# A change to a kernel

A Trainium2 kernel in raw Bass. Each change is traced through the code before it is run; then its result is given, and at the end why.

## The inputs

From the reference program:

~~~python
D_MODEL = 1024
BATCH = 1
SEQ = 1024
DEPTH = 1
CHUNK = 64
MIX_WIDTH = D_MODEL
ATTN_WIDTH = MIX_WIDTH // 2
SSM_WIDTH = MIX_WIDTH - ATTN_WIDTH
HEAD_DIM = 64
N_HEADS = ATTN_WIDTH // HEAD_DIM
Q_BLOCK = 128
SSM_GROUP = 16
N_SSM_GROUPS = SSM_WIDTH // SSM_GROUP
SSM_STATE = 64
DT_MIN = 1e-3
DT_MAX = 1e-1
IN_WIDTH = 3 * ATTN_WIDTH + N_HEADS + SSM_WIDTH
N_EXPERTS = 32
TOP_K = 4
D_FF = D_MODEL
SWIGLU_LIMIT = 7.0
SWIGLU_ALPHA = 1.702
MOE_BLOCK = 128
PLE_DIM = 256
NORM_EPS = 1e-5
kernel_name = "hymba_s5_fox_moe_ple_encoder"
~~~

The reference program's inputs, by name, type and shape:

~~~text
x: float32 [1, 1024, 1024]
p: float32 [1, 1, 1024, 256]
norm_mix_g: float32 [1, 1024]
w_in: float32 [1, 1024, 2056]
b_f: float32 [1, 8]
lam_re: float32 [1, 32, 64]
lam_im: float32 [1, 32, 64]
log_dt: float32 [1, 32]
b_re: float32 [1, 32, 64, 16]
b_im: float32 [1, 32, 64, 16]
c_re: float32 [1, 32, 16, 64]
c_im: float32 [1, 32, 16, 64]
d_skip: float32 [1, 512]
w_glu: float32 [1, 512, 512]
b_glu: float32 [1, 512]
attn_out_g: float32 [1, 512]
ssm_out_g: float32 [1, 512]
w_out: float32 [1, 1024, 1024]
norm_ffn_g: float32 [1, 1024]
w_router: float32 [1, 1024, 32]
b_router: float32 [1, 32]
w_gu: float32 [1, 32, 1024, 2048]
b_gu: float32 [1, 32, 2048]
w_dn: float32 [1, 32, 1024, 1024]
b_dn: float32 [1, 32, 1024]
norm_ple_g: float32 [1, 1024]
w_ple_gate: float32 [1, 1024, 1024]
w_ple_proj: float32 [1, 256, 1024]
norm_final_g: float32 [1024]
~~~

## The kernel

This version passes the check below. Parts that the changes do not touch are left out, as marked.

~~~python
from contextlib import ExitStack
import math
import numpy as np
import concourse.bass as bass
from concourse import mybir
ALU = mybir.AluOpType
ACT = mybir.ActivationFunctionType
F32 = mybir.dt.float32
BF16 = mybir.dt.bfloat16
I32 = mybir.dt.int32
U32 = mybir.dt.uint32
AX_X = mybir.AxisListType.X
AX_XY = mybir.AxisListType.XY
P = 128
D = 1024
T = 1024
KT = D // P
HEADS, DH = 8, 64
QT = T // P
CH = 8
NCH = T // CH
SSW = 512
SC = 16
NG = SSW // SC
GP = NG // 2
NB = 4
GB = GP // NB
E = 32
TOPK = 4
W = 256
FT = 8
WIDTHS = (96, 108, 112, 120, 128, 232, 64, 200, 192, 168, 144, 136)
WMAX = max(WIDTHS)
SPLITS = -(-T // WMAX)
def runs_of(kind):
    last = [c for c in range(len(WIDTHS)) if c + 1 == len(WIDTHS) or kind(WIDTHS[c + 1]) != kind(WIDTHS[c])]
    return [(kind(WIDTHS[c]), c) for c in last]
TURNED = (112, 120, 128, 108) + tuple(w for w in WIDTHS if w > P)
def store_kind(w):
    return ("groups" if w <= 96 else "turned" if w in TURNED else "rows", -(-w // 32))
def turn_kind(w):
    return -(-w // 32) if w in TURNED else 0
GR = 32
ND = 4
DQ = D // ND
NGR = -(-WIDTHS[0] // GR)
NW = len(WIDTHS)
MAXPASS = E + (T * TOPK - E) // WMAX + NW - 1
ROWS = T * TOPK
EPS = 1e-5
FAR = 1e30
O_GMIX, O_GSSM, O_BGLU = 0, 8, 12
O_LR, O_LI, O_LDT = 16, 32, 48
O_BR, O_BI, O_CR, O_CI = 64, 320, 576, 832
O_GATT = 1088
O_GFFN = 1092
N_SMALL = 1100
O_ID, O_TRI, O_IOTA, O_PIDX, O_TID, O_QD, O_MA = 0, 128, 256, 384, 385, 393, 394
N_CONST = 522
PROJ = ([("u", t) for t in range(8)] + [("v", t) for t in range(8)] + [("f", n) for n in range(2)]
        + [("k", m, n) for m in range(4) for n in range(2)] + [("q", m, n) for m in range(4) for n in range(2)])
PIECES = [(k, b) for b in range(NB) for k in ("prep", "state", "out")]
PIECE_AFTER = {}
OUT_BANK = [0] * (NB - 1) + [6]
_n = 0
for _i, _u in enumerate(PROJ):
    if _u[0] in "vkq":
        _n += 1
        if _n % 2 == 0:
            PIECE_AFTER[_i] = PIECES[_n // 2 - 1]
WO_BANK = [0, 2, 4] + [2 * (w % 2) for w in range(3, 16)]
TILES = [(p, i) for p in range(HEADS // 2) for i in (0, 7, 1, 6, 2, 5, 3, 4)]
NT = len(TILES)
AHEAD = 3
UNITS = [sum(1 + (i >= 4) for _, i in TILES[:s]) for s in range(NT + 1)]
def turn_groups(i):
    return [(0, 0), (1, 0)] if i < 4 else [(0, 0), (0, 1), (1, 1), (1, 0)]
def build(nc, x_cm, x_tm, pT, small, consts, b_f, d_skipT, b_router, gains, w_in, w_glu, w_out,
          w_router, w_router_q, w_gu, w_dn, b_exp, b_gu, b_dn, w_ple_gate, w_ple_proj, out, hs, ys, cum):
    with ExitStack() as ctx:
        sem = {}
        def S(name):
            if name not in sem:
                sem[name] = ctx.enter_context(nc.semaphore(name))
            return sem[name]
        base = (nc.sbuf_base + 127) // 128 * 128
        R_Q = base
        R_H = R_Q + 32768
        R_K = R_H + 32768
        R_V = R_K + 32768
        R_PT = R_V + 16640
        R_U = R_PT + 18432
        R_S = R_U + 16384
        R_C = R_S + 48640
        cursor = [R_C]
        def at(name, shape, dt, offset):
            return nc.alloc_sbuf_tensor_at(name, shape, dt, offset=offset)
        def sb(name, shape, dt=F32):
            size = int(np.prod(shape[1:])) * (2 if dt == BF16 else 4)
            t = at(name, shape, dt, cursor[0])
            cursor[0] += (size + 31) // 32 * 32
            return t
        ps = ctx.enter_context(nc.psum_tensor("ps", [P, 8, 512], F32))
        cst = sb("cst", [P, O_MA])
        par = sb("par", [P, N_SMALL])
        ident = cst[:, O_ID:O_ID + P]
        tri = cst[:, O_TRI:O_TRI + P]
        iota32 = cst[:, O_IOTA:O_IOTA + 32]
# ... lines 109 to 155 left out
        kA = at("kA", [P, HEADS // 2, T], F32, R_K)
        vA = at("vA", [P, QT, 512], F32, R_V)
        cumb = at("cumb", [P, 2, 2, T], F32, R_K + 16384)
        sc01 = at("sc01", [P, 2, 2, T], F32, R_Q)
        sc23 = at("sc23", [P, 2, 2, T], F32, R_H + 16384)
        probT = at("probT", [P, 2, 2, QT, P], F32, R_PT)
        attnT = at("attnT", [P, 4, T], F32, R_H)
        u = at("u", [P, NG, CH, SC], F32, R_U)
# ... lines 164 to 223 left out
        CW = (NW * 33 * 4 + 31) // 32 * 32
# ... lines 225 to 232 left out
        cbase = at("cbase", [P, NW, 33], F32, R_S + 24768)
        assert 5 * CW <= 8192 and 24768 + CW <= 26912 and 46080 + CW <= 48192
        slf = at("slf", [P, 32], F32, o); o += 128
        fold = at("fold", [P, 3, 32], F32, R_S + 48192)
# ... lines 237 to 239 left out
        before = at("before", [1, 32], F32, R_V + 33920)
# ... lines 241 to 278 left out
        assert o <= R_C
        def scores_of(s):
            return sc01[:, s % 2] if s % 4 < 2 else sc23[:, s % 2]
        def quarter_rows(t, a_):
            return hs[ND * P * t:ND * P * t + ND * P, :].rearrange("(r j a) d -> a j r d", r=4, a=ND)[a_]
        def turn_32(v, dst, src):
            return v.transpose(dst.rearrange("p c (r j) -> p r c j", r=4), src.rearrange("p (r c i) -> p r c i", r=4, i=32))
        block = ctx.enter_context(nc.Block())
        @block.sync
        def _(sp):
# ... lines 289 to 299 left out
            def toeplitz(b):
                sp.wait_ge(S("kd_ready"), b + 1)
                for t in range(CH):
                    sp.dma_start(toep[SC * t:SC * t + SC, :, SC * t:P], ksb[:, :, 0:P - SC * t]).then_inc(S("tp_ld"), 16)
# ... lines 304 to 308 left out
            def cum_rows(p):
                sp.dma_start(cumb[:, p % 2, :, :], cum[2 * p:2 * p + 2, :].unsqueeze(0).to_broadcast([P, 2, T])).then_inc(S(f"cb_ld{p % 2}"), 16)
# ... lines 311 to 314 left out
            cum_rows(1)
            sp.wait_ge(S("sy_mm"), NB)
            sp.dma_start(wglu[:, :, :], w_glu).then_inc(S("glu_ld"), 16)
            for p in (2, 3):
                sp.wait_ge(S("low_ready"), 2 * UNITS[8 * (p - 1)])
                cum_rows(p)
            sp.wait_ge(S("gel_out"), 8)
            for r in range(4):
                for a_ in range(4):
                    sp.dma_start(gx[32 * a_:32 * a_ + 32, r, :, :], gtm[32 * r:32 * r + 32, a_, :, :]).then_inc(S("gx_ld"), 16)
            sp.wait_ge(S("tr_mm"), 2 * UNITS[NT])
            sp.dma_start(x1[:, :, :], x_tm).then_inc(S("out_ld"), 16)
            sp.dma_start(gffn[:, :], gains[:, 0:D]).then_inc(S("glu_ld"), 16)
# ... lines 328 to 343 left out
            def gu_chunk(e, f):
                sp.dma_start(wg[:, f], w_gu[bass.ds(e, 1), f].rearrange("o p k g m -> (o p) k g m")).then_inc(S(f"in_ld{f}"), 16)
# ... lines 346 to 356 left out
            def wait_at(name, value):
                sp.wait_ge(S(name), value)
                sp.sem_inc(S("passed"), 1)
            def table(b):
                e = sp.value_load(passrow[0:1, bass.ds(4 * b, 1)], min_val=0, max_val=E - 1)
                return e
            def dn_chunk(e, j):
                sp.dma_start(wd[:, 2 * j:2 * j + 2], w_dn[bass.ds(e, 1), j].rearrange("o p f m -> (o p) f m")).then_inc(S(f"dn_ld{j}"), 16)
# ... lines 365 to 392 left out
        def _(pool):
            g = nc.gpsimd
            chain = [0]
            def link(ins):
                chain[0] += 1
                ins.then_inc(S("pool_chain"), 1)
                pool.wait_ge(S("pool_chain"), chain[0])
# ... lines 400 to 417 left out
            def bc(a, n):
                return a.unsqueeze(2).to_broadcast([P, GB, n, SC])
            def bt(a, n):
                return a.unsqueeze(3).to_broadcast([P, GB, n, SC])
            pool.wait_ge(S("coef_ready"), 1)
            for b in range(NB):
# ... lines 424 to 465 left out
                pool.wait_ge(S("xi_ready"), b + 1)
            pool.wait_ge(S("sy_evac"), NB)
            gel_f = gel[:, :, :, :].rearrange("p g t c -> p (g t c)")
            u_f = u[:, :, :, :].rearrange("p g t c -> p (g t c)")
            def gelu_in(q):
                c = slice(512 * q, 512 * q + 512)
                link(g.tensor_tensor(gel_f[:, c], u_f[:, c], u_f[:, c], ALU.mult))
                link(g.tensor_scalar(gel_f[:, c], gel_f[:, c], 0.044715, 1.0, ALU.mult, ALU.add))
                g.tensor_tensor(gel_f[:, c], gel_f[:, c], u_f[:, c], ALU.mult).then_inc(S("gel_in"), 1)
            def gelu_out(q):
                c = slice(512 * q, 512 * q + 512)
                gs = slice(4 * q, 4 * q + 4)
                pool.wait_ge(S("gel_th"), q + 1)
                link(g.tensor_scalar(gel_f[:, c], gel_f[:, c], 1.0, 0.5, ALU.add, ALU.mult))
                g.tensor_tensor(gtm[:, q // 2, :, 64 * (q % 2):64 * (q % 2) + 64].rearrange("p t (g c) -> p g t c", c=SC), gel[:, gs, :, :], u[:, gs, :, :], ALU.mult).then_inc(S("gel_out"), 1)
            def head_squares(p):
                pool.wait_ge(S("at_evac"), 8 * p + 8)
                for n in range(2):
                    c = slice(512 * n, 512 * n + 512)
# ... lines 485 to 496 left out
            for s in range(NT):
                _, i = TILES[s]
                pool.wait_ge(S("rd_ready"), s + 1)
                for a_ in range(2):
                    rows = scores_of(s)[:, a_, 0:(i + 1) * P]
                    g.tensor_scalar(rows, rows, rden[:, s % 4, a_:a_ + 1], 1.0, ALU.mult, ALU.mult).then_inc(S("pn_ready"), 1)
                if s % 2 == 0 and s < 16:
                    gelu_in(s // 2)
                if 17 <= s < 25:
                    gelu_out(s - 17)
                if s >= 11 and s % 8 == 3:
                    head_squares(s // 8 - 1)
            head_squares(3)
            def gather(half, rows, groups=4):
                for r in range(groups):
                    g.indirect_dma_start(xg[:, half, DQ * r:DQ * r + DQ], None, hs[:, :], bass.IndirectOffsetOnAxis(ap=rows[:, r, half:half + 1], axis=0)
                                         ).then_inc(S(f"rows{half}_ld"), 16)
# ... lines 514 to 530 left out
            def wait_at(name, value):
                pool.wait_ge(S(name), value)
                pool.sem_inc(S("passed"), 1)
            def gather_pass(b, ahead):
                n_then = pool.value_load(passrow[0:1, bass.ds(4 * b + 4 * ahead + 2, 1)], min_val=0, max_val=W)
                wait_at("xt_evac", b + ahead)
                g.tensor_copy(rowc[:, :, :], rowq[:, :, bass.ds(2 * b + 2 * ahead, 2)]).then_inc(S("rowc_ready"), 1)
                wait_at("rowc_ready", b + ahead)
                gather(0, rowc)
                with pool.If(n_then > P):
                    gather(1, rowc)
                with pool.Else():
                    for r in range(4):
                        pool.dma_start(xg[32 * r:32 * r + 32, 1, 0:32], b_router[32 * r:32 * r + 32, :]).then_inc(S("rows1_ld"), 16)
# ... lines 545 to 583 left out
        def _(act):
# ... lines 585 to 594 left out
            def piece(kind, b):
                if kind == "prep":
                    act.wait_ge(S("ut_mm"), b + 1)
                    a.activation(ugT[:, :, :], ps[:, 0:2, :].rearrange("p b (s j) -> p (b s) j", j=NCH), ACT.Copy).then_inc(S("ut_evac"), 1)
                    act.wait_ge(S("bt_mm"), b + 1)
                    a.activation(bm_r[:, :, :], ps[:, 6, :].rearrange("p (s j) -> p s j", j=P), ACT.Copy)
                    a.activation(bm_i[:, :, :], ps[:, 7, :].rearrange("p (s j) -> p s j", j=P), ACT.Copy).then_inc(S("bt_evac"), 1)
                    act.wait_ge(S("kk_mm"), b + 1)
                    for gp in range(GB):
                        ins = a.activation(ksb[:, 2 * gp:2 * gp + 2, :], ps[32 * gp:32 * gp + SC, 0:2, 0:P], ACT.Copy)
                    ins.then_inc(S("k_evac"), 1)
                if kind == "out":
                    act.wait_ge(S("sy_mm"), b + 1)
                    for s in range(2):
                        g0 = 2 * b * GB
                        ins = a.activation(u[:, g0 + s:g0 + 2 * GB:2].rearrange("p g t c -> p g (t c)"), ps[:, OUT_BANK[b] + s, :].rearrange("p (g n) -> p g n", g=GB), ACT.Copy)
                    ins.then_inc(S("sy_evac"), 1)
            def s5_angles():
                act.wait_ge(S("par_ld"), 16)
                act.wait_ge(S("small_ld"), 80)
                a.activation(cf[:, 0, :], par[:, O_LDT:O_LDT + GP], ACT.Exp).then_inc(S("angle_step"), 1)
                act.wait_ge(S("angle_step"), 2)
                a.activation(cf[:, 2, :], cf[:, 1, :], ACT.Exp)
                a.activation(cf[:, 3, :], cf[:, 1, :], ACT.Exp, scale=float(CH))
                a.activation(cf[:, 6, :], cf[:, 4, :], ACT.Sin)
                a.activation(cf[:, 7, :], cf[:, 5, :], ACT.Sin).then_inc(S("angle_step"), 1)
            for i, un in enumerate(PROJ):
# ... lines 622 to 629 left out
                        s5_angles()
                elif un[0] == "v":
                    a.activation(vA[:, un[1], :], ps[:, bank, :], ACT.Copy,
                                 scale=rtok[:, 8 + un[1]:9 + un[1]]).then_inc(S("pj_evac"), 1)
                elif un[0] == "f":
                    if un[1] == 1:
                        act.wait_ge(S("lf_in"), 1)
                        a.activation(azf[:, :], azf[:, :], ACT.Exp, scale=-1.0).then_inc(S("act_chain"), 1)
                        act.wait_ge(S("act_chain"), 1)
                        a.activation(azf[:, :], azf[:, :], ACT.Ln, bias=1.0).then_inc(S("lf_out"), 1)
                if i in PIECE_AFTER and i < len(PROJ) - 1:
                    piece(*PIECE_AFTER[i])
            def exp(s):
                _, i = TILES[s]
                for a_ in range(2):
                    act.wait_ge(S("low_ready"), 2 * UNITS[s + 1] - 1 + a_)
                    rows = scores_of(s)[:, a_, 0:(i + 1) * P]
                    a.activation(rows, rows, ACT.Exp, bias=low[:, s % 4, a_:a_ + 1], scale=-1.0,
                                 accum_out=den[:, s % 4, a_:a_ + 1]).then_inc(S("exp_done"), 1)
            def turned_first(s):
                _, i = TILES[s]
                if s >= 2:
                    act.wait_ge(S("pv_mm"), s - 1)
                for j, (a_, c) in enumerate(turn_groups(i)):
                    if j % 2 == 0:
                        n = min(4, i + 1 - 4 * c)
                        act.wait_ge(S("tr_mm"), 2 * UNITS[s] + j + 1)
                        a.activation(probT[:, s % 2, a_, 4 * c:4 * c + n, :], ps[:, 4, 0:n * P].rearrange("p (k q) -> p k q", q=P),
                                     ACT.Copy).then_inc(S("ta_evac"), 1)
            exp(0)
            piece("out", NB - 1)
            for s in range(1, AHEAD):
                exp(s)
            for s in range(NT):
                turned_first(s)
                if s + AHEAD < NT:
                    exp(s + AHEAD)
                if s % 2 == 0 and 2 <= s < 18:
                    q = s // 2 - 1
                    act.wait_ge(S("gel_in"), q + 1)
                    c = gel[:, 4 * q:4 * q + 4, :, :].rearrange("p g t c -> p (g t c)")
                    a.activation(c, c, ACT.Tanh, scale=math.sqrt(2 / math.pi)).then_inc(S("gel_th"), 1)
            for n in range(8):
                co, hf = n // 2, n % 2
                act.wait_ge(S("gl_mm"), n + 1)
                a.activation(sgl[:, n % 2, :], ps[:, 4 + n % 2, :], ACT.Sigmoid, bias=par[:, O_BGLU + co:O_BGLU + co + 1]).then_inc(S("gl_sig"), 1)
                act.wait_ge(S("gl_out"), n + 1)
                a.activation(sqs[:, co, hf * 512:hf * 512 + 512], osg[:, n % 2, :], ACT.Square)
                a.activation(ssmT[:, co, hf * 512:hf * 512 + 512], osg[:, n % 2, :], ACT.Copy,
                             scale=par[:, O_GSSM + co:O_GSSM + co + 1]).then_inc(S("ssm_ready"), 1)
            act.wait_ge(S("sm_ready"), 1)
            a.activation(rss[:, :], rss[:, :], ACT.Sqrt).then_inc(S("sd_ready"), 1)
            def ffn_norm(t):
                act.wait_ge(S("x1_ready"), t + 1)
                a.activation(hn[:, t, :], x1[:, t, :], ACT.Square, accum_out=ssum[:, t:t + 1]).then_inc(S("row_sq"), 1)
                act.wait_ge(S("row_ms"), t + 1)
                a.activation(ssum[:, t:t + 1], ssum[:, t:t + 1], ACT.Sqrt).then_inc(S("row_sd"), 1)
# ... lines 687 to 700 left out
            a.activation(ssum[:, 7:8], ssum[:, 7:8], ACT.Sqrt).then_inc(S("row_sd"), 1)
            a.activation(selq[:, :, :, :], ident.rearrange("p (r j) -> p r j", r=4).unsqueeze(2).to_broadcast([P, 4, ND, 32]), ACT.Copy).then_inc(S("selq_ready"), 1)
            act.wait_ge(S("top_ready"), 1)
            a.activation(ex4[:, :, :], ex4[:, :, :], ACT.Exp).then_inc(S("ge_ready"), 1)
# ... lines 705 to 707 left out
            act.wait_ge(S("hs_st"), 16 * 6)
            def gates_in(half, part):
                t = 4 * half + part
                for k in range(TOPK):
                    ins = a.activation(gsp[:, k, t, :], oh[:, t, k, :], ACT.Copy, scale=gates[:, t, k:k + 1])
                if part == 3:
                    ins.then_inc(S("gs_ready"), 1)
            def gates_turned(half):
                act.wait_ge(S("cnt_mm"), 3 + half)
                a.activation(gdT[:, half, :], ps[:, 7, half * P:half * P + P], ACT.Copy).then_inc(S("ht_evac"), 1)
            def bias_out(r):
                for j in range(4):
                    act.wait_ge(S("wo_mm"), 17 + 4 * r + j)
                    a.activation(x1[:, 4 * (r // 2) + j, 512 * (r % 2):512 * (r % 2) + 512], ps[:, 2 + j, :], ACT.Copy).then_inc(S("wo_evac"), 1)
            def tokens_in(q):
                act.wait_ge(S("hot_ready"), q + 1)
                for t in (2 * q, 2 * q + 1):
                    c = ohc[:, TOPK * t:TOPK * t + TOPK, :].rearrange("p k c -> p (k c)")
                    a.activation(c, c, ACT.Copy, scale=tid[:, t:t + 1]).then_inc(S("tok_ready"), 1)
            for part in range(4):
                gates_in(0, part)
            gates_turned(0)
            gates_in(1, 0)
            act.wait_ge(S("hs_st"), 16 * 8)
            bias_out(0)
            for part in range(1, 4):
                gates_in(1, part)
            gates_turned(1)
            for q in range(4):
# ... lines 737 to 739 left out
            def y_out(b, n):
                act.wait_ge(S("y_free"), b + 1)
                act.wait_ge(S("dn_mm"), b * 4 + 4)
                ins = a.activation(yb[:, 0, 0:512], ps[:, 2, :], ACT.Copy)
                if n > 512:
                    ins = a.activation(yb[:, 0, 512:n], ps[:, 3, 0:n - 512], ACT.Copy)
                ins.then_inc(S("y_evac"), 1)
# ... lines 747 to 758 left out
            def ple_norm(t):
                act.wait_ge(S("x2_ready"), t + 1)
                a.activation(sqj[:, :], x1[:, t, :], ACT.Square, accum_out=ssum[:, t:t + 1]).then_inc(S("row_sq"), 1)
                act.wait_ge(S("row_ms"), t + 9)
                a.activation(ssum[:, t:t + 1], ssum[:, t:t + 1], ACT.Sqrt).then_inc(S("row_sd"), 1)
            def gate_in(t):
                act.wait_ge(S("nt_mm"), t + 1)
                a.activation(xnT[:, t % 2, :, :].rearrange("p k j -> p (k j)"), ps[:, 0:2, :].rearrange("p b n -> p (b n)"),
                             ACT.Copy).then_inc(S("nt_evac"), 1)
            def ple_gate(t, n):
                act.wait_ge(S("pg_mm"), 2 * t + n + 1)
                if t:
                    act.wait_ge(S("x3_half"), 2 * t + n - 1)
                a.activation(sgp[:, n * 512:n * 512 + 512], ps[:, 2 + n, :], ACT.Sigmoid).then_inc(S("pg_sig"), 1)
            def fin_norm(t):
                a.activation(sdj[:, :], ones[:, 0:1], ACT.Sqrt)
                if t < 7:
                    act.wait_ge(S("x3_half"), 2 * t + 2)
                    a.activation(sqj[:, :], x1[:, t, :], ACT.Square, accum_out=rstd[:, t:t + 1]).then_inc(S("zs_ready"), 1)
                else:
                    act.wait_ge(S("x3_half"), 2 * t + 1)
                    a.activation(sqj[:, 0:512], x1[:, t, 0:512], ACT.Square, accum_out=rstd[:, 0:1]).then_inc(S("zs_ready"), 1)
                    act.wait_ge(S("x3_half"), 2 * t + 2)
                    a.activation(sqj[:, 512:D], x1[:, t, 512:D], ACT.Square, accum_out=rstd[:, t:t + 1]).then_inc(S("zs_ready"), 1)
                act.wait_ge(S("zm_ready"), t + 1)
                a.activation(rstd[:, t:t + 1], rstd[:, t:t + 1], ACT.Sqrt).then_inc(S("zd_ready"), 1)
# ... lines 785 to 800 left out
        def _(dve):
            v = nc.vector
            chain = [0]
            def link(ins):
                chain[0] += 1
                ins.then_inc(S("dve_chain"), 1)
                dve.wait_ge(S("dve_chain"), chain[0])
            v.memset(ones[:, :], 1.0).then_inc(S("ones_ready"), 1)
            lr, li = par[:, O_LR:O_LR + GP], par[:, O_LI:O_LI + GP]
            C = lambda i: cf[:, i, :]
# ... lines 811 to 832 left out
            def cmul(o_r, o_i, a_r, a_i, b_r, b_i, x, y):
                v.tensor_tensor(x, a_r, b_r, ALU.mult)
                link(v.tensor_tensor(y, a_i, b_i, ALU.mult))
                link(v.tensor_tensor(o_r, x, y, ALU.subtract))
                v.tensor_tensor(x, a_r, b_i, ALU.mult)
                link(v.tensor_tensor(y, a_i, b_r, ALU.mult))
                link(v.tensor_tensor(o_i, x, y, ALU.add))
# ... lines 840 to 948 left out
            dve.wait_ge(S("small_ld"), 80)
            v.tensor_copy(ident_b[:, :], ident)
            dve.wait_ge(S("par_ld"), 16)
            dve.wait_ge(S("small_ld"), 80)
# ... lines 953 to 958 left out
            for i, un in enumerate(PROJ):
# ... lines 960 to 985 left out
                if i in PIECE_AFTER:
                    kind, b = PIECE_AFTER[i]
                    if kind == "state":
                        batch_scan(b)
                    if kind == "out" and b + 1 < NB:
                        batch_coef(b + 1)
            def row_low(s):
                p, i = TILES[s]
                if s >= 4:
                    dve.wait_ge(S("tr_mm"), 2 * UNITS[s - 3])
                for c in range(1 + (i >= 4)):
                    un = UNITS[s] + c
                    w = min(512, (i + 1) * P - 512 * c)
                    dve.wait_ge(S("s_mm"), un + 1)
                    for a_ in range(2):
                        lo = low[:, s % 4, a_:a_ + 1]
                        if c:
                            dve.wait_ge(S("low_ready"), 2 * un - 1 + a_)
                        v.tensor_tensor_reduce(scores_of(s)[:, a_, 512 * c:512 * c + w], ps[:, 2 * (un % 2) + a_, 0:w],
                                               cumb[:, p % 2, a_, 512 * c:512 * c + w], 1.0, lo if c else 3e38,
                                               ALU.add, ALU.min, lo).then_inc(S("low_ready"), 1)
            def recip(s):
                dve.wait_ge(S("exp_done"), 2 * s + 2)
                v.reciprocal(rden[:, s % 4, :], den[:, s % 4, :]).then_inc(S("rd_ready"), 1)
            def turned_second(s):
                _, i = TILES[s]
                if s >= 2:
                    dve.wait_ge(S("pv_mm"), s - 1)
                for j, (a_, c) in enumerate(turn_groups(i)):
                    if j % 2:
                        n = min(4, i + 1 - 4 * c)
                        dve.wait_ge(S("tr_mm"), 2 * UNITS[s] + j + 1)
                        v.tensor_copy(probT[:, s % 2, a_, 4 * c:4 * c + n, :],
                                      ps[:, 5, 0:n * P].rearrange("p (k q) -> p k q", q=P)).then_inc(S("tb_evac"), 1)
            def heads_out(s):
                p, i = TILES[s]
                dve.wait_ge(S("pv_mm"), s + 1)
                v.tensor_copy(attnT[:, p, :].rearrange("p (t j) -> p j t", j=NCH)[:, 16 * i:16 * i + 16, :],
                              ps[:, 6 + s % 2, 0:P].rearrange("p (j t) -> p j t", t=CH)).then_inc(S("at_evac"), 1)
            dve.wait_ge(S("c_st"), 16)
            dve.wait_ge(S("pj_evac"), len(PROJ))
            dve.wait_ge(S("cb_ld0"), 16)
            for s in range(AHEAD):
                row_low(s)
            recip(0)
            row_low(AHEAD)
            recip(1)
            for s in range(NT):
                if s + 2 < NT:
                    recip(s + 2)
                if s and s + AHEAD < NT:
                    if (s + AHEAD) % 8 == 0:
                        p = (s + AHEAD) // 8
                        dve.wait_ge(S(f"cb_ld{p % 2}"), 16 * (p // 2) + 16)
                    row_low(s + AHEAD)
                turned_second(s)
                if s >= 1:
                    heads_out(s - 1)
                if s >= NT - AHEAD:
                    if s == NT - AHEAD:
                        dve.wait_ge(S("gx_ld"), 256)
                    for r in ((0, 1), (2,), (3,))[s - NT + AHEAD]:
                        v.transpose(gT[:, :, :].rearrange("p c (t r j) -> p r t c j", r=4, j=32)[:, r],
                                    gx[:, r, :, :].rearrange("p t (c i) -> p t c i", i=32)).then_inc(S("gt_evac"), 1)
            heads_out(NT - 1)
            def add_squares(n):
                co, hf = n // 2, n % 2
                dve.wait_ge(S("ssm_ready"), n + 1)
                if n >= 4:
                    dve.wait_ge(S("sqs_ready"), n - 3)
                half = sqs[:, 0, hf * 512:hf * 512 + 512]
                v.tensor_tensor(half, half, sqs[:, co, hf * 512:hf * 512 + 512], ALU.add).then_inc(S("sqs_ready"), 1)
            for n in range(8):
                co, hf = n // 2, n % 2
                dve.wait_ge(S("gl_sig"), n + 1)
                if n >= 2:
                    dve.wait_ge(S("ssm_ready"), n - 1)
                v.tensor_tensor(osg[:, n % 2, :], gT[:, co, hf * 512:hf * 512 + 512], sgl[:, n % 2, :], ALU.mult).then_inc(S("gl_out"), 1)
                if n >= 3:
                    add_squares(n - 1)
# ... lines 1066 to 1070 left out
            def resid_attn(t, n):
                w = 2 * t + n
                xx = x1[:, t, n * 512:n * 512 + 512]
                dve.wait_ge(S("wa_mm"), w + 1)
                link(v.scalar_tensor_tensor(xx, ps[:, WO_BANK[w], :], rss[:, 8 + t:9 + t], xx, ALU.mult, ALU.add))
            def resid_ssm(t, n):
                w = 2 * t + n
                xx = x1[:, t, n * 512:n * 512 + 512]
                dve.wait_ge(S("wo_mm"), w + 1)
                v.scalar_tensor_tensor(xx, ps[:, WO_BANK[w] + 1, :], rss[:, t:t + 1], xx, ALU.mult, ALU.add).then_inc(S("wo_evac"), 1)
            def resid(t, n):
                resid_attn(t, n)
                resid_ssm(t, n)
            def norm_rows(t):
                dve.wait_ge(S("wo_evac"), 2 * t + 2)
                v.nop().then_inc(S("x1_ready"), 1)
                dve.wait_ge(S("row_sq"), t + 1)
                v.tensor_scalar(ssum[:, t:t + 1], ssum[:, t:t + 1], 1.0 / D, EPS, ALU.mult, ALU.add).then_inc(S("row_ms"), 1)
                dve.wait_ge(S("row_sd"), t + 1)
                link(v.reciprocal(rstd[:, t:t + 1], ssum[:, t:t + 1]))
                v.scalar_tensor_tensor(hn[:, t, :], x1[:, t, :], rstd[:, t:t + 1], gffn[:, :], ALU.mult, ALU.mult).then_inc(S("hn_ready"), 1)
            def logit_parts(t):
                dve.wait_ge(S("rt_mm"), t + 1)
                v.tensor_copy(lgp[:, t % 2, :], ps[:, 6 + t % 2, 0:P]).then_inc(S("part_evac"), 1)
# ... lines 1095 to 1118 left out
            def router_turn(t):
                dve.wait_ge(S(f"quart_ld{t % 2}"), 64 * (t // 2) + 64)
                if t >= 2:
                    dve.wait_ge(S("rt_mm"), t - 1)
                turn_32(v, h2T[:, t % 2, :, :], hq[:, t % 2, :]).then_inc(S("ht_evac"), 1)
            link(v.tensor_reduce(fold[:, 0, :], ident.rearrange("p (j e) -> p e j", j=4), AX_X, ALU.add))
            link(v.tensor_copy(fold[:, 1:3, :], fold[:, 0:1, :].to_broadcast([P, 2, 32])))
            link(v.tensor_tensor(wr[:, :, :], wr[:, :, :], par[:, O_GFFN:O_GFFN + KT].unsqueeze(2).to_broadcast([P, KT, 32]), ALU.mult))
# ... lines 1127 to 1159 left out
            R = lambda i: rt[:, i, :]
            RW = R(3)
# ... lines 1162 to 1188 left out
            link(v.tensor_tensor(cbase[:, :, 0:32], cmask[:, :, 0:32], cnum[:, :, 0:32], ALU.mult))
            v.tensor_copy(first[:, :], before[:, 31:32]).then_inc(S("first_ready"), 1)
            link(v.tensor_reduce(R(4), cbase[:, :, 0:32].rearrange("p c e -> p e c"), AX_X, ALU.add))
            link(v.tensor_tensor(cin[:, :, 0:32], cmask[:, :, 0:32], cwid[:, :, 0:32], ALU.mult))
# ... lines 1193 to 1236 left out
            def turn_in(half):
                return v.transpose(xT[:, :, P * half:P * half + P].rearrange("p c (r j) -> p r c j", r=4),
                                   xg[:, half, :].rearrange("p (r c i) -> p r c i", r=4, i=32))
# ... lines 1240 to 1255 left out
                def glu_out(f):
                    dve.wait_ge(S("sig_ready"), b * FT + f + 1)
                    v.tensor_tensor(tb[:, f % 2, :], gb[:, f % 2, :], sg[:, f % 2, :], ALU.mult).then_inc(S("tb_ready"), 1)
                    dve.wait_ge(S("tb_ready"), b * FT + f + 1)
                    v.scalar_tensor_tensor(actT[:, f, :], ub[:, f % 2, :], -6.0, tb[:, f % 2, :],
                                           ALU.max, ALU.mult).then_inc(S("act_ready"), 1)
# ... lines 1262 to 1339 left out
        def _(pe):
            m = nc.tensor
            pe.wait_ge(S("ones_ready"), 1)
            def keep_busy(n):
                for _ in range(n):
                    m.matmul(ps[:, 7, 384:512], ones[:, :], ones[:, :], start=True, stop=True, skip_group_check=True)
            keep_busy(16)
            def piece(kind, b):
                if kind == "prep":
                    if b == 0:
                        pe.wait_ge(S("par_ld"), 16)
                        pe.wait_ge(S("small_ld"), 80)
                        pe.wait_ge(S("pj_evac"), 8)
                        pe.wait_ge(S("rtok_ready"), 1)
                    else:
                        pe.wait_ge(S("sy_evac"), b)
                    for s in range(2 * GB):
                        g = 2 * GB * b + s
                        ins = m.transpose(ps[:, s // 4, (s % 4) * P:(s % 4) * P + P], u[:, g, :, :].rearrange("p t c -> p (t c)"), ident)
                    ins.then_inc(S("ut_mm"), 1)
                    pe.wait_ge(S("coef_r"), b + 1)
                    pe.wait_ge(S("coef_i"), b + 1)
                    for s in range(GB):
                        m.transpose(ps[:, 6, s * P:s * P + P], ba_r[:, s, :, :].rearrange("p t c -> p (t c)"), ident)
                        ins = m.transpose(ps[:, 7, s * P:s * P + P], ba_i[:, s, :, :].rearrange("p t c -> p (t c)"), ident)
                    ins.then_inc(S("bt_mm"), 1)
                    pe.wait_ge(S("ut_evac"), b + 1)
                    for part, (o_b, ca) in enumerate(((O_BR, ca_r), (O_BI, ca_i))):
                        for gp in range(GB):
                            col = GB * b + gp
                            for hf in (0, 64):
                                ins = m.matmul(ps[32 * gp:32 * gp + SC, hf // 64, 0:P], par[hf:hf + 64, o_b + col * SC:o_b + col * SC + SC],
                                               ca[hf:hf + 64, gp, 0:CH, :], start=(part == 0), stop=(part == 1), skip_group_check=True)
                    ins.then_inc(S("kk_mm"), 1)
                elif kind == "state":
                    pe.wait_ge(S("bt_evac"), b + 1)
                    for bank, bm in ((6, bm_r), (7, bm_i)):
                        for s in range(2 * GB):
                            gp, hf = s // 2, 64 * (s % 2)
                            ins = m.matmul(ps[hf:hf + 64, bank, gp * P:gp * P + P], bm[:, gp, hf:hf + 64], ugT[:, s, :], start=True, stop=True)
                    ins.then_inc(S("z_mm"), 1)
                else:
                    pe.wait_ge(S("k_evac"), b + 1)
                    pe.wait_ge(S("tp_ld"), 16 * CH * (b + 1))
                    for s in range(2 * GB):
                        m.matmul(ps[:, OUT_BANK[b] + s % 2, (s // 2) * P:(s // 2) * P + P], ugT[:, s, :], toep[:, s, :],
                                 start=(s < 2), stop=False, skip_group_check=True)
                    pe.wait_ge(S("xr_ready"), b + 1)
                    pe.wait_ge(S("xi_ready"), b + 1)
                    for xs, ca in ((xs_r, ca_r), (xs_i, ca_i)):
                        for s in range(2 * GB):
                            gp, hf = s // 2, 64 * (s % 2)
                            ins = m.matmul(ps[:, OUT_BANK[b] + s % 2, gp * P:gp * P + P], xs[hf:hf + 64, gp, :], ca[hf:hf + 64, gp, 1:CH + 1, :],
                                           start=False, stop=(xs is xs_i), skip_group_check=True)
                    ins.then_inc(S("sy_mm"), 1)
            def u_step(t, k):
                return m.matmul(ps[:, 2 + t, :], hT[:, k, t:T:CH], w_u[:, k, :], start=(k == 0), stop=(k == KT - 1))
            for k in range(KT // 2 + 1):
                pe.wait_ge(S("h_ready"), k + 1)
# ... lines 1399 to 1405 left out
            for t in range(4):
# ... lines 1407 to 1409 left out
                if t == 1:
                    pe.wait_ge(S("ms_ready"), 1)
                    pe.wait_ge(S("small_ld"), 80)
                    for c in range(16):
                        toks = rbc[:, c:T:CH] if c < 8 else rbc[:, (c - 8) * P:(c - 7) * P]
                        ins = m.transpose(ps[:, (0, 1, 6, 7)[c // 4], (c % 4) * P:(c % 4) * P + P], toks, ident)
                    ins.then_inc(S("rtok_mm"), 1)
            for i, un in enumerate(PROJ):
# ... lines 1418 to 1439 left out
                        ins = m.matmul(ps[:, bank, :], w_[:, k, un[1] * P:un[1] * P + P], hT[:, k, 512 * un[2]:512 * un[2] + 512],
                                       start=(k == 0), stop=(k == KT - 1))
                ins.then_inc(S("pj_mm"), 1)
                if i in PIECE_AFTER and i < len(PROJ) - 1:
                    piece(*PIECE_AFTER[i])
            def scores(s):
                p, i = TILES[s]
                for c in range(1 + (i >= 4)):
                    un = UNITS[s] + c
                    if un >= 2:
                        pe.wait_ge(S("low_ready"), 2 * un - 2)
                    w = min(512, (i + 1) * P - 512 * c)
                    diag = (i * P) // 512 == c
                    for a_ in range(2):
                        hf = DH * a_
                        ins = m.matmul(ps[:, 2 * (un % 2) + a_, 0:w], qA[hf:hf + DH, p, i * P:i * P + P],
                                       kA[hf:hf + DH, p, 512 * c:512 * c + w], start=True, stop=not diag)
                    if diag:
                        for a_ in range(2):
                            ins = m.matmul(ps[:, 2 * (un % 2) + a_, w - P:w], ident_b[:, :], mask_qk[:, :], start=False, stop=True)
                    ins.then_inc(S("s_mm"), 1)
            def turn_probs(s, part):
                _, i = TILES[s]
                for j, (a_, c) in enumerate(turn_groups(i)):
                    if j // 2 != part:
                        continue
                    n = min(4, i + 1 - 4 * c)
                    before = UNITS[s] + part
                    pe.wait_ge(S("pn_ready"), 2 * s + 1 + a_)
                    if before:
                        pe.wait_ge(S("tb_evac" if j % 2 else "ta_evac"), before)
                    for k in range(n):
                        ins = m.transpose(ps[:, 4 + j % 2, k * P:k * P + P], scores_of(s)[:, a_, (4 * c + k) * P:(4 * c + k) * P + P], ident)
                    ins.then_inc(S("tr_mm"), 1)
            def values(s):
                p, i = TILES[s]
                pe.wait_ge(S("ta_evac"), UNITS[s + 1])
                pe.wait_ge(S("tb_evac"), UNITS[s + 1])
                if s >= 2:
                    pe.wait_ge(S("at_evac"), s - 1)
                else:
                    pe.wait_ge(S("sy_evac"), NB)
                for k in range(i + 1):
                    for a_ in range(2):
                        hf = DH * a_
                        ins = m.matmul(ps[hf:hf + DH, 6 + s % 2, 0:P], vA[:, k, P * p + hf:P * p + hf + DH], probT[:, s % 2, a_, k, :],
                                       start=(k == 0), stop=(k == i))
                ins.then_inc(S("pv_mm"), 1)
            pe.wait_ge(S("pj_evac"), len(PROJ) - 2)
            pe.wait_ge(S("sy_evac"), NB - 1)
            pe.wait_ge(S("k_evac"), NB)
            scores(0)
            pe.wait_ge(S("pj_evac"), len(PROJ))
            scores(1)
            piece("out", NB - 1)
            for s in range(2, AHEAD):
                scores(s)
            for s in range(NT):
                if s + AHEAD < NT:
                    scores(s + AHEAD)
                turn_probs(s, 0)
                if s >= 1:
                    values(s - 1)
                turn_probs(s, 1)
            values(NT - 1)
            pe.wait_ge(S("gt_evac"), 4)
            pe.wait_ge(S("glu_ld"), 16)
            pe.wait_ge(S("ta_evac"), UNITS[NT])
            pe.wait_ge(S("tb_evac"), UNITS[NT])
            for n in range(8):
                co, hf = n // 2, n % 2
                if n >= 2:
                    pe.wait_ge(S("gl_sig"), n - 1)
                for k in range(4):
                    ins = m.matmul(ps[:, 4 + n % 2, :], wglu[:, k, co * P:co * P + P], gT[:, k, hf * 512:hf * 512 + 512],
                                   start=(k == 0), stop=(k == 3))
                ins.then_inc(S("gl_mm"), 1)
            def row_squares():
                pe.wait_ge(S("sqs_ready"), 6)
                pe.wait_ge(S("sqa_ready"), 3)
                for c in range(16):
                    sq = sqs[:, 0, c * P:c * P + P] if c < 8 else sqat[:, (c - 8) * P:(c - 7) * P]
                    ins = m.matmul(ps[:, 7, c:c + P], sq, ones[:, :], start=True, stop=True, skip_group_check=True)
                ins.then_inc(S("ss_mm"), 1)
            def attn_part(t, n, ks=range(4)):
                w = 2 * t + n
                if w >= 3:
                    pe.wait_ge(S("wo_evac"), w - 1)
                for k in ks:
                    ins = m.matmul(ps[:, WO_BANK[w], :], attnT[:, k, t * P:t * P + P], wout[:, k, n * 512:n * 512 + 512], start=(k == 0), stop=(k == 3))
                if ks[-1] == 3:
                    ins.then_inc(S("wa_mm"), 1)
            def ssm_part(t, n, ks=range(4)):
                w = 2 * t + n
                for k in ks:
                    ins = m.matmul(ps[:, WO_BANK[w] + 1, :], ssmT[:, k, t * P:t * P + P], wout[:, 4 + k, n * 512:n * 512 + 512],
                                   start=(k == 0), stop=(k == 3))
                if ks[-1] == 3:
                    ins.then_inc(S("wo_mm"), 1)
            def project(t, n):
                attn_part(t, n)
                ssm_part(t, n)
            def turn_block(t, h):
                pe.wait_ge(S("wo_evac"), 2 * t + h + 1)
                if t == 7 and h == 0:
                    pe.wait_ge(S("ht_evac"), 7)
                for k in range(4 * h, 4 * h + 4):
                    ins = m.transpose(ps[:, 4 + h, (k % 4) * P:(k % 4) * P + P], x1[:, t, k * P:k * P + P], ident)
                ins.then_inc(S("ht_mm"), 1)
            def route(t):
                pe.wait_ge(S("ht_evac"), t + 1 if t < 7 else 9)
                if t >= 2:
                    pe.wait_ge(S("rt_evac"), t - 1)
                for k in range(KT):
                    j = 32 * (k % 4)
                    ins = m.matmul(ps[j:j + 32, 6 + t % 2, 0:P], (wr if t >= 6 else wrq)[:, k, :], h2T[:, t % 2, k, :],
                                   start=(k < 4), stop=(k >= 4), skip_group_check=True)
                ins.then_inc(S("rt_mm"), 1)
            def fold_parts(t):
                pe.wait_ge(S("part_evac"), t + 1)
                m.matmul(ps[:, 6 + t % 2, 256:352], lgp[:, t % 2, :], fold[:, :, :].rearrange("p j e -> p (j e)"),
                         start=True, stop=True, skip_group_check=True).then_inc(S("lg_mm"), 1)
# ... lines 1562 to 1600 left out
            def gates_turn(half):
                pe.wait_ge(S("gs_ready"), half + 1)
                for k in range(TOPK):
                    ins = m.matmul(ps[:, 7, half * P:half * P + P], gsp[:, k, 4 * half:4 * half + 4, :].rearrange("p t e -> p (t e)"), ident,
                                   start=(k == 0), stop=(k == TOPK - 1), skip_group_check=True)
                ins.then_inc(S("cnt_mm"), 1)
            ends = []
            def load_end():
                c = len(ends)
                ends.append(pe.value_load(endi[0:1, c:c + 1], min_val=c + 1, max_val=MAXPASS))
            def rows_in(r, loads=0):
                for j in range(4):
                    m.matmul(ps[:, 2 + j, :], ident, x1[:, 4 * (r // 2) + j, 512 * (r % 2):512 * (r % 2) + 512], start=True, stop=False,
                             skip_group_check=True)
                    if j < loads:
                        load_end()
            def bias(r, banks, alone):
                i, n = r // 2, r % 2
                for j in range(4):
                    ins = m.matmul(ps[:, banks[j], :], gdT[32 * j:32 * j + 32, i, :], bdn[32 * j:32 * j + 32, 512 * n:512 * n + 512],
                                   start=alone, stop=True, skip_group_check=True)
                    if not alone:
                        ins.then_inc(S("wo_mm"), 1)
                if alone:
                    ins.then_inc(S("wo_mm"), 1)
# ... lines 1626 to 1658 left out
            def down_cols(f, quarter, n):
                return wd[:, f, :].rearrange("p (o r i) -> p r o i", r=4, i=32)[:, quarter:quarter + n]
            def expert_pass(b, w):
                pe.wait_ge(S("xt_evac"), b + 1)
# ... lines 1663 to 1724 left out
            def turn_tail(t):
                pe.wait_ge(S("xn_ready"), t + 1)
                if t:
                    pe.wait_ge(S("nt_evac"), t)
                for k in range(KT):
                    ins = m.transpose(ps[:, k // 4, (k % 4) * P:(k % 4) * P + P], xn[:, t % 2, k * P:k * P + P], ident)
                ins.then_inc(S("nt_mm"), 1)
            def gate(t, n):
                if n == 0:
                    pe.wait_ge(S("nt_evac"), t + 1)
                if t:
                    pe.wait_ge(S("pg_sig"), 2 * t + n - 1)
                for k in range(KT):
                    ins = m.matmul(ps[:, 2 + n, :], xnT[:, t % 2, k, :], wpg[:, k, n * 512:n * 512 + 512], start=(k == 0), stop=(k == KT - 1))
                ins.then_inc(S("pg_mm"), 1)
# ... lines 1740 to 1746 left out
def shape_constants():
    c = np.zeros((P, N_CONST), np.float32)
    i = np.arange(P)
    c[:, O_ID:O_ID + P] = np.eye(P, dtype=np.float32)
    c[:, O_TRI:O_TRI + P] = (i[:, None] < i[None, :])
    c[:, O_MA:O_MA + P] = np.where(i[None, :] <= i[:, None], 0.0, FAR)
    c[:, O_IOTA:O_IOTA + P] = np.arange(P)
    c[:, O_TID:O_TID + 8] = i[:, None] + P * np.arange(8)
    c[:, O_PIDX] = i
    c[:, O_QD] = i // 32
    return c
def kernel(x, p, norm_mix_g, w_in, b_f, lam_re, lam_im, log_dt, b_re, b_im, c_re, c_im, d_skip, w_glu, b_glu,
# ... lines 1759 to 1762 left out
    A = np.asarray
    cont = np.ascontiguousarray
    def col(a):
        return A(a).reshape(-1, P).T
    def kmaj(a):
        a = A(a)
        return cont(a.reshape(-1, P, a.shape[-1]).transpose(1, 0, 2))
    def quarters(a):
        a = A(a)
        return cont(a.reshape(ND, KT, 32, a.shape[-1]).transpose(0, 2, 1, 3).reshape(P, KT, a.shape[-1]))
    def quarters_512(a):
        a = A(a)
        return cont(a.reshape((4, 4, 32) + a.shape[1:]).swapaxes(1, 2).reshape((P, 4) + a.shape[1:]))
    def pairs(a):
        a = A(a)
        a = a.reshape((GP, 2, 64) + a.shape[2:])
        return np.moveaxis(a, 0, 2).reshape(P, -1)
# ... lines 1780 to 1789 left out
    ins = {
        "x_cm": kmaj(x2.T), "x_tm": x2.reshape(P, 8, D), "pT": ple, "small": small, "consts": shape_constants(),
        "b_f": A(b_f).reshape(8, 1), "d_skipT": A(d_skip).reshape(NG, SC).T,
        "b_router": np.broadcast_to(A(b_router).reshape(1, E), (P, E)),
        "gains": np.broadcast_to(np.concatenate([A(norm_ffn_g[0]), A(norm_ple_g[0]), A(norm_final_g)]), (P, 3 * D)),
        "w_in": kmaj(w_in[0]), "w_glu": quarters_512(A(w_glu[0]).reshape(SSW, 4, 4, 32).transpose(0, 2, 1, 3).reshape(SSW, SSW)),
# ... lines 1796 to 1801 left out
    for name, a in ins.items():
        arrays[f"in_{name}"] = cont(a)
        aps.append(nc.dram_tensor(f"in_{name}", a.shape, mybir.dt.from_np(a.dtype), kind="ExternalInput").ap())
    out = nc.dram_tensor("out", (P, 8, D), F32, kind="ExternalOutput").ap()
    hs = nc.dram_tensor("normalised_rows", (ND * T, DQ), F32).ap()
    ys = nc.dram_tensor("expert_rows", (ROWS + W, D), F32).ap()
    cum = nc.dram_tensor("gate_sums", (HEADS, T), F32).ap()
# ... lines 1809 to 1812 left out
~~~

## The check

Each version is built for the chip and then run in the instruction-level simulator with its race detector on. The run must end, and the outputs must be finite and agree with the reference within bounds. A version can fail by a data race, a semaphore race, a deadlock, NaN or inf, wrong values, a read of memory that it has not written, or a refusal by the build. The simulator fills memory that was never written with NaN and refuses most reads of bytes that still belong to an earlier tile. The race detector takes semaphore waits and drains, with what follows from them, as order. Queue order serves between TensorE's matmuls and transposes, except in the row-tile case below; on another engine it does not order a compute instruction's write after an earlier compute instruction's read, whatever the distance. It also counts as data races, when nothing orders them, two engines on one PSUM bank and 32-partition quadrant, reads included; two matmuls from different row tiles of one tiling mode into one bank and quadrant; and two Pool instructions in which different Q7 cores both read or both write the same 16 partitions, the cores being counted from each operand's start partition. A wait on an engine's compute instruction covers its earlier compute instructions. Most reads of SBUF or PSUM bytes last written under another tensor's name are refused, padding included.

## Change 1, to the kernel above

~~~diff
--- before.py
+++ after.py
@@ -75,6 +75,8 @@
 UNITS = [sum(1 + (i >= 4) for _, i in TILES[:s]) for s in range(NT + 1)]
 def turn_groups(i):
     return [(0, 0), (1, 0)] if i < 4 else [(0, 0), (0, 1), (1, 1), (1, 0)]
+def turn_bank(un, j):
+    return 4 + (2 * un + j % 2) % 3
 def build(nc, x_cm, x_tm, pT, small, consts, b_f, d_skipT, b_router, gains, w_in, w_glu, w_out,
           w_router, w_router_q, w_gu, w_dn, b_exp, b_gu, b_dn, w_ple_gate, w_ple_proj, out, hs, ys, cum):
     with ExitStack() as ctx:
@@ -654,7 +656,7 @@
                     if j % 2 == 0:
                         n = min(4, i + 1 - 4 * c)
                         act.wait_ge(S("tr_mm"), 2 * UNITS[s] + j + 1)
-                        a.activation(probT[:, s % 2, a_, 4 * c:4 * c + n, :], ps[:, 4, 0:n * P].rearrange("p (k q) -> p k q", q=P),
+                        a.activation(probT[:, s % 2, a_, 4 * c:4 * c + n, :], ps[:, turn_bank(UNITS[s] + j // 2, j), 0:n * P].rearrange("p (k q) -> p k q", q=P),
                                      ACT.Copy).then_inc(S("ta_evac"), 1)
             exp(0)
             piece("out", NB - 1)
@@ -1016,12 +1018,12 @@
                         n = min(4, i + 1 - 4 * c)
                         dve.wait_ge(S("tr_mm"), 2 * UNITS[s] + j + 1)
                         v.tensor_copy(probT[:, s % 2, a_, 4 * c:4 * c + n, :],
-                                      ps[:, 5, 0:n * P].rearrange("p (k q) -> p k q", q=P)).then_inc(S("tb_evac"), 1)
+                                      ps[:, turn_bank(UNITS[s] + j // 2, j), 0:n * P].rearrange("p (k q) -> p k q", q=P)).then_inc(S("tb_evac"), 1)
             def heads_out(s):
                 p, i = TILES[s]
                 dve.wait_ge(S("pv_mm"), s + 1)
                 v.tensor_copy(attnT[:, p, :].rearrange("p (t j) -> p j t", j=NCH)[:, 16 * i:16 * i + 16, :],
-                              ps[:, 6 + s % 2, 0:P].rearrange("p (j t) -> p j t", t=CH)).then_inc(S("at_evac"), 1)
+                              ps[:, 7, P * (s % 2):P * (s % 2) + P].rearrange("p (j t) -> p j t", t=CH)).then_inc(S("at_evac"), 1)
             dve.wait_ge(S("c_st"), 16)
             dve.wait_ge(S("pj_evac"), len(PROJ))
             dve.wait_ge(S("cb_ld0"), 16)
@@ -1464,12 +1466,16 @@
                     if j // 2 != part:
                         continue
                     n = min(4, i + 1 - 4 * c)
-                    before = UNITS[s] + part
+                    un = UNITS[s] + part
                     pe.wait_ge(S("pn_ready"), 2 * s + 1 + a_)
-                    if before:
-                        pe.wait_ge(S("tb_evac" if j % 2 else "ta_evac"), before)
+                    if turn_bank(un, j) == 6:
+                        pe.wait_ge(S("sy_evac"), NB)
+                    if j % 2 and un >= 1:
+                        pe.wait_ge(S("ta_evac"), un)
+                    if j % 2 == 0 and un >= 2:
+                        pe.wait_ge(S("tb_evac"), un - 1)
                     for k in range(n):
-                        ins = m.transpose(ps[:, 4 + j % 2, k * P:k * P + P], scores_of(s)[:, a_, (4 * c + k) * P:(4 * c + k) * P + P], ident)
+                        ins = m.transpose(ps[:, turn_bank(un, j), k * P:k * P + P], scores_of(s)[:, a_, (4 * c + k) * P:(4 * c + k) * P + P], ident)
                     ins.then_inc(S("tr_mm"), 1)
             def values(s):
                 p, i = TILES[s]
@@ -1482,7 +1488,7 @@
                 for k in range(i + 1):
                     for a_ in range(2):
                         hf = DH * a_
-                        ins = m.matmul(ps[hf:hf + DH, 6 + s % 2, 0:P], vA[:, k, P * p + hf:P * p + hf + DH], probT[:, s % 2, a_, k, :],
+                        ins = m.matmul(ps[hf:hf + DH, 7, P * (s % 2):P * (s % 2) + P], vA[:, k, P * p + hf:P * p + hf + DH], probT[:, s % 2, a_, k, :],
                                        start=(k == 0), stop=(k == i))
                 ins.then_inc(S("pv_mm"), 1)
             pe.wait_ge(S("pj_evac"), len(PROJ) - 2)
@@ -1498,9 +1504,9 @@
                 if s + AHEAD < NT:
                     scores(s + AHEAD)
                 turn_probs(s, 0)
+                turn_probs(s, 1)
                 if s >= 1:
                     values(s - 1)
-                turn_probs(s, 1)
             values(NT - 1)
             pe.wait_ge(S("gt_evac"), 4)
             pe.wait_ge(S("glu_ld"), 16)
~~~

### Trace

1. The diff, hunk by hunk.
- `turn_bank(un, j)` = `4 + (2 * un + j % 2) % 3`: a rotation over PSUM banks 4, 5, 6.
- ScalarE `turned_first` reads bank `turn_bank(UNITS[s] + j // 2, j)` instead of 4; increments `ta_evac`.
- VectorE `turned_second` reads the same function instead of bank 5; increments `tb_evac`. `heads_out` reads bank 7, columns `P * (s % 2)` to `+P`, instead of bank `6 + s % 2`.
- TensorE `turn_probs` writes bank `turn_bank(un, j)`; the wait on `before` is replaced by waits on `sy_evac`, `ta_evac` >= `un`, `tb_evac` >= `un - 1`.
- TensorE `values` writes bank 7, columns `P * (s % 2)`; its waits are unchanged.
- Main loop: `turn_probs(s, 1)` moves ahead of `values(s - 1)`.

2. Numbering. TILES runs i = 0, 7, 1, 6, 2, 5, 3, 4 per head pair, so UNITS = 0, 1, 3, 4, 6, 7, 9, 10, 12, and UNITS[32] = 48. Number the transposed groups g = 2·un + j % 2, from 0 to 95. The bank is 4 + g % 3, and `tr_mm` reaches g + 1 after group g. Even g is evacuated by ScalarE (`ta_evac` = g/2 + 1), odd g by VectorE (`tb_evac` = (g + 1)/2). Do writer and readers name the same bank? The writer has `un = UNITS[s] + part` with `j // 2 == part`; the readers have `UNITS[s] + j // 2`. The reader's wait `2 * UNITS[s] + j + 1` equals g + 1. For s = 1, j = 0..3: g = 2, 3, 4, 5, banks 6, 4, 5, 6 on both sides. The indices match.

3. Reuse of banks 4 to 6. Group g overwrites group g − 3, which has the other parity.
- Even g = 2·un: g − 3 = 2(un − 2) + 1, read by VectorE, done at `tb_evac` = un − 1. The line `pe.wait_ge(S("tb_evac"), un - 1)` for un >= 2 gives exactly that. g = 4 waits for 1 (group 1, bank 5); g = 94, un = 47, waits for 46 (group 91, bank 5).
- Odd g = 2·un + 1: g − 3 = 2(un − 1), read by ScalarE, done at `ta_evac` = un. `pe.wait_ge(S("ta_evac"), un)` gives that. g = 3 waits for 1 (group 0, bank 4); g = 95 waits for 47 (group 92, bank 6).
- Can ScalarE and VectorE read one bank together? The read of g waits on `tr_mm`, whose write waited on the read of g − 3, so the chain separates them.

4. First use of bank 6. `OUT_BANK[3]` = 6, so `piece("out", NB - 1)` writes banks 6 and 7 and ScalarE reads them, ending with `sy_evac` = 4. Group 2 is the first into bank 6, and `pe.wait_ge(S("sy_evac"), NB)` stands before it. ScalarE issues that piece right after `exp(0)`, ahead of its main loop, so the wait can be met. Groups 0 and 1 use banks 4 and 5 behind the same `pj_evac` wait as their first use before. After the loop the GLU matmuls into banks 4 and 5 wait for `ta_evac` and `tb_evac` at 48, which covers all 96 groups.

5. The moved call and deadlock. TensorE trip s: `scores(s + 3)`, both parts of `turn_probs(s)`, `values(s - 1)`. ScalarE's `turned_first(s)` and VectorE's `turned_second(s)` wait for `pv_mm` >= s − 1, which comes from `values(s - 2)` in trip s − 1, so it precedes all of trip s. Part 1 of s = 1 has un = 2: g = 4 needs `tb_evac` 1, from `turned_second(0)`; g = 5 needs `ta_evac` 2, group 2, from `turned_first(1)`, which needs only `tr_mm` 3. For a middle trip, s = 9 (i = 7, UNITS = 13): g = 28 needs `tb_evac` 13 (group 25, tile 8); g = 29 needs `ta_evac` 14 (group 26, tile 9, needing `pv_mm` 8 from trip 8). On the way to `turned_second(s - 1)`, VectorE passes `row_low(s + 2)`, fed by `scores(s + 2)` from trip s − 1, and `recip(s + 1)`, fed by `exp(s + 1)` behind `turned_first(s - 2)`. None of these needs `values(s - 1)`. No cycle appears, and each new wait counts increments from a single engine.

6. probT slots. `values(s - 1)` reads slot (s − 1) % 2 after `ta_evac` and `tb_evac` >= UNITS[s]. The evacuations of tile s write slot s % 2 after `pv_mm` >= s − 1. The two slots are separate bytes and the reorder leaves both waits in force.

7. Accumulation flags in bank 7. Within `values(s)` the groups a_ = 0 and a_ = 1 write partitions 0–63 and 64–127, different quadrants. The `start=True` of `values(s)` clears the written bits of the whole bank on its quadrants. The Trainium skill (PSUM — Partial Sum Buffer) states that this clears bits only and leaves the data readable, and that matmuls complete in program order, so the group of `values(s - 1)` is finished by then. Its result in the other 128 columns survives. Columns end at 256 of 512, and the operands are legal for both engines.

8. Bank 7 between TensorE and VectorE. The writer of tile s waits `pe.wait_ge(S("at_evac"), s - 1)` for s >= 2, else `sy_evac` >= NB. The reader waits `dve.wait_ge(S("pv_mm"), s + 1)` and `heads_out(s)` raises `at_evac` to s + 1. Is the write of `values(s)` ordered against the read of `heads_out(s - 1)`?
- `values(0)` writes columns 0–127 and sets `pv_mm` to 1. `heads_out(0)` reads them on all 128 partitions, in VectorE trip 1 after `turned_second(1)`.
- `values(1)` writes columns 128–255 of bank 7 in TensorE trip 2. Its waits: `ta_evac` and `tb_evac` >= UNITS[2] = 3, and `sy_evac` >= 4. `tb_evac` = 3 is the last copy of `turned_second(1)`, issued before `heads_out(0)`, so it does not cover that read.
- Earlier TensorE waits in trip 2 (i = 1, un = 3): `tb_evac` >= 2 and `ta_evac` >= 3, both from tile 1. `scores(5)` waits `low_ready` >= 2·7 − 2 = 12 and then 14, from `row_low(3)` and `row_low(4)`; `row_low(4)` stands in VectorE trip 1 ahead of `heads_out(0)`. `pn_ready` 5 and 6 descend from `recip(2)` in VectorE trip 0, and Pool's `at_evac` wait first comes at s = 11.
- In the other direction `heads_out(0)` waits only for `pv_mm` 1, while `values(1)` gives 2.
- Middle and last trips: `values(9)` waits `at_evac` 8, which is `heads_out(7)`, not `heads_out(8)`; `values(31)` waits 30, not the 31 of `heads_out(30)`.

The wait `s - 1` fitted two alternating banks. The Trainium skill (PSUM — Partial Sum Buffer) says two engines on one bank and quadrant collide even at disjoint columns, and the check counts this as a data race. The pair is unordered in both directions.

9. Remaining places. Of the later users of banks 6 and 7, `row_squares` and `route` are called from lines left out; their order is not judged here.

10. Weighing. The three-bank rotation closes with its `ta_evac`, `tb_evac` and `sy_evac` waits, the reorder forms no cycle, and the values would survive the flag clearing. The one fault is the shared bank 7: the TensorE write of `values(1)` and the VectorE read of `heads_out(0)` have no semaphore path between them on any schedule, and the pattern repeats up to tile 31. A build-time objection to the accumulation groups in bank 7 is not shown by any printed line. The forecast is a data race, a PSUM bank conflict on bank 7.

Verdict before the run: it fails with a data race (chance of passing: 4 in 100).

### Result

The version failed with a data race.

~~~text
PsumBankConflict: PSUM bank conflict (core 0): PE WRITE(ps) and the earlier DVE READ(ps) both use PSUM bank 7, partitions 0-31, and nothing orders them: the earlier instruction is DVE instruction #291 and engine PE is only synchronized with DVE instructions through #290.
Prior Instruction I-4346 : DVE TensorCopy wait:S[pv_mm]>=1 out=[dt.float32@attnT_99_set:[[4096, 128], [1, 16], [128, 8]]] in=[dt.float32@ps_set+3584:[[4096, 128], [1, 128]]]  update:S[at_evac]++1
Current Instruction I-7223 :  PE Matmult wait:S[sy_evac]>=4 out=[dt.float32@ps_set+3712:[[4096, 64], [1, 128]]] in=[dt.float32@probT_98_set+2048:[[4096, 128], [1, 128]], dt.float32@vA_94_set:[[4096, 128], [1, 64]]] start_tensor_calc=True stop_tensor_calc=False tile_size=(128, 64) tile_position=(0, 0) 
~~~

## Trying a fix

Step 8 found it: PE's write at `ps`+3712 is `values(1)`, DVE #291 at +3584 is `heads_out(0)`, and PE is synchronized only through #290. With one shared bank 7, `values(s)` must wait for `at_evac` >= s from s = 1.

~~~diff
--- before.py
+++ after.py
@@ -1482,6 +1482,6 @@
                 pe.wait_ge(S("ta_evac"), UNITS[s + 1])
                 pe.wait_ge(S("tb_evac"), UNITS[s + 1])
-                if s >= 2:
-                    pe.wait_ge(S("at_evac"), s - 1)
+                if s >= 1:
+                    pe.wait_ge(S("at_evac"), s)
                 else:
                     pe.wait_ge(S("sy_evac"), NB)
~~~

`at_evac` >= s is raised by `heads_out(s - 1)`, so every bank 7 read ends before `values(s)` writes. That read needs `pv_mm` s from TensorE trip s, while `values(s)` stands in trip s + 1; VectorE trip s also needs only scores and transposes issued by trip s, so no cycle forms. `values(0)` keeps `sy_evac`, which covers the bank's earlier reader. The remaining risk is a later conflict in left-out lines. Chance of passing: 90 in 100.

The patched version passed the check.

The run confirms that `at_evac` >= `s` orders each bank 7 write after the previous tile's read; the patched version was not run on a chip. It cures the fault and keeps the whole change, giving up any overlap of `values(s)` with `heads_out(s - 1)`. The forecast's "needs only scores and transposes" is too narrow: `turned_second(s)` also needs `pv_mm` >= `s - 1` from `values(s - 2)`, `recip(s + 2)` needs ScalarE's `exp(s + 2)`, and some trips wait for `cb_ld` or `gx_ld`. None of these needs `values(s)`, so no cycle forms.

## Why change 1 failed

The Trainium skill (PSUM — Partial Sum Buffer) gives the rule: two engines must be kept apart per bank and 32-partition quadrant, even at disjoint columns. Before the change, `6 + s % 2` put neighbouring tiles on different banks, so `s - 1` covered the last read of the bank being written.

A chip would be harmed when the two accesses overlap in time: the skill page reports `PSUM_COLLISION`, status 1004 and wrong read data (not run on a chip).

The trace in hindsight. Step 8 decided it: it named the pair and showed that `tb_evac` = 3 stops short of the read. Step 9 left the calls of `row_squares` and `route` unjudged. The patched version keeps the rotation, the reordered loop and the column halves of bank 7, and the check finds no fault in those places. The doubt in step 10 about a build objection is settled, since the failing version was built and ran. The trace named no second fault, and none showed.

To carry over. When two alternating PSUM banks are merged into column halves of one bank, recount the writer's wait on the evacuation semaphore, including the early trips that skip it. That wait, or another path, must order the write against the read of the tile just before, because disjoint columns in one bank and quadrant do not keep two engines apart.
